# Layer with gated linear attention, RG-LRU, layer norms and gated feed-forward

A Trainium2 kernel in raw Bass, and a series of changes to it. Each change is traced through the code, then its result is given.

The kernel runs one layer over 1024 prompt and 64 sample tokens, with activations held as a high part and a low part so that each large product is three matmuls in `split_product`. SP streams weight pieces into `raw`, ACT makes the high copy, Pool makes the low one, and for the input projections PE multiplies into `ps[0]` to `ps[2]`, one bank per token chunk. ACT, DVE and PE share the other banks for the gates, the chunked attention (`scores`, `mask`, `attend`, `take`) and the feed-forward rows. Each engine has its own instruction stream, and counted semaphores such as `in_done`, `in_read`, `prep_ready` and `ln_z` order every hand-over. On DVE the helper `step` adds a wait where one instruction depends on an earlier one of the same engine.

## The inputs

The reference program's inputs, by name, type and shape:

~~~text
x_prompt: float32 [1, 1024, 1024]
x_sample: float32 [8, 8, 1024]
state_gla: float32 [1, 8, 4, 64, 128]
state_rglru: float32 [1, 8, 512]
state_conv: float32 [1, 8, 3, 512]
w_in: float32 [1, 1024, 2576]
gla_w_gate: float32 [1, 16, 256]
gla_b_gate: float32 [1, 256]
gla_norm_g: float32 [1, 128]
rg_conv_w: float32 [1, 4, 512]
rg_conv_b: float32 [1, 512]
rg_w_a: float32 [1, 8, 64, 64]
rg_b_a: float32 [1, 512]
rg_w_x: float32 [1, 8, 64, 64]
rg_b_x: float32 [1, 512]
rg_lambda: float32 [1, 512]
w_out: float32 [1, 1024, 1024]
ln1_g: float32 [1, 1024]
ln1_b: float32 [1, 1024]
ffn_w_gate: float32 [1, 1024, 2816]
ffn_w_up: float32 [1, 1024, 2816]
ffn_w_down: float32 [1, 2816, 1024]
ln2_g: float32 [1, 1024]
ln2_b: float32 [1, 1024]
~~~

## The kernel

This version passes the check below. Parts that the changes do not touch are left out, as marked.

~~~python
from contextlib import ExitStack
import concourse.bass as bass
from concourse import mybir
F32 = mybir.dt.float32
F32R = mybir.dt.float32r
ACT = mybir.ActivationFunctionType
ALU = mybir.AluOpType
P = 128
D = 1024
KC = D // P
TP = 1024
NB, LS = 8, 8
TS = NB * LS
T = TP + TS
NT = -(-T // P)
CH = [(0, 3 * P), (3 * P, 3 * P), (6 * P, T - 6 * P)]
CW = CH[0][1]
F = 2816
NF = F // P
NG = NF // 2
DK, DV, CHUNK = 64, 128, 64
STEPS = TP // P
RANK = 16
ZP = 32 + RANK
COL_Q, COL_G, COL_Z, COL_XR, COL_GR = 0, 1024, 1536, 1552, 2064
ALPHA = 2.0 ** 0.25
LN_EPS, RMS_EPS = 1e-5, 1e-6
N_XR, N_QKV, N_GR, N_G, N_WO, N_FFN = 1, 5, 13, 17, 21, 29
def tokens(i):
    return i * P, min(P, T - i * P)
def chunk_of(i):
    return i // 3
def out_bank(n):
    return n % 8 if n < NT else (7, 0, 1, 2)[(n - NT) % 4]
def units(last):
    return [(j, k) for k in range(3) for j in range(2)] if last else [(j, k) for j in range(2) for k in range(3)]
def turns_after(i):
    return range(2 * i - 2, 2 * i) if 0 < i < NT - 2 else range(2 * NT - 6, 2 * NT - 2) if i == NT - 1 else ()
DOWN = (0, 1, 2, 3, 4, 5, 8, 6, 7)
LN2 = (0, 1, 2, 3, 4, 5, 6, 8, 7)
LAST_DOWN = {2: (0, 1, 2), 4: (3, 4, 5), 5: (8, 6, 7)}
LAST_ROWS = {2: [(do, i) for i in (0, 1, 2) for do in ("take", "norm")],
             4: [("take", 3), ("norm", 3), ("take", 4), ("norm", 4), ("take", 5)],
             5: [("norm", 5), ("take", 8), ("take", 6), ("norm", 6), ("norm", 8), ("take", 7), ("norm", 7)]}
LAST_NORM = {2: (0, 1, 2), 4: (3, 4), 5: (5, 6, 8, 7)}
WO_EARLY = 4
Z_AFTER = (3, 6, NT - 1)
class Steps:
    def __init__(self, eng, sem):
        self.eng, self.sem, self.base, self.k = eng, sem, 0, 0
    def __call__(self, ins):
        ins.then_inc(self.sem, 1)
        self.k += 1
        self.eng.wait_ge(self.sem, self.base + self.k)
    def enter(self, i, per):
        self.saved, self.per = self.base + self.k, per
        self.base, self.k = i * per + self.saved, 0
    def leave(self, n):
        assert self.k == self.per, (self.k, self.per)
        self.base, self.k = self.saved + n * self.per, 0
def build(nc, x_prompt, x_sample, state_gla, state_rglru, state_conv, w_in, gla_w_gate, gla_b_gate,
# ... lines 62 to 65 left out
    with ctx:
        def at(name, shape, offset, dt=F32):
            return nc.alloc_sbuf_tensor_at(name, shape, dt, offset=BASE + offset)
        def sem(name):
            return ctx.enter_context(nc.semaphore(name))
        BASE = 16512
        TB = T * 4
        R_HIGH, R_LOW = 0, 8 * TB
        R_OHS = 16 * TB
        R_X = R_OHS + NT * 4096
        R_G = R_X + 32768
        R_RING = R_G + 45056
        R_RAW = R_RING + 4 * TB
        R_CONST = R_RAW + 8192
# ... lines 80 to 140 left out
        def const(name, shape):
            size = 4
            for s in shape[1:]:
                size *= s
            out = at(name, shape, c_at[0])
            c_at[0] += -(-size // 32) * 32
            return out
# ... lines 148 to 168 left out
        assert c_at[0] <= 229344 - BASE, c_at[0] - (229344 - BASE)
        st_in = at("st_in", [P, 4, 32], R_OHS + 8 * TB)
        st_out = at("st_out", [P, 4, 36], R_OHS + 8 * TB + 512)
        st_rows = at("st_rows", [36, 512], R_X)
        par_rows = at("par_rows", [35, P], R_X + 2048)
        ps = [ctx.enter_context(nc.psum_tensor(f"ps{b}", [P, 512], F32)) for b in range(8)]
        x_loaded = [sem(f"x_loaded{i}") for i in range(NT)]
        raw_loaded = [sem("raw_loaded0"), sem("raw_loaded1")]
        params_loaded, gw_loaded, state_loaded = sem("params_loaded"), sem("gw_loaded"), sem("state_loaded")
        gla_state_loaded, ln1_loaded, ln2_loaded = sem("gla_state_loaded"), sem("ln1_loaded"), sem("ln2_loaded")
        out_stored, states_stored = sem("out_stored"), sem("states_stored")
        ident_made, consts_made, gw_zeroed = sem("ident_made"), sem("consts_made"), sem("gw_zeroed")
        turned, turned_high, turned_low = sem("turned"), sem("turned_high"), sem("turned_low")
# ... lines 182 to 185 left out
        states_back, states_rows = sem("states_back"), sem("states_rows")
        dve_step, act_step, pool_step = sem("dve_step"), sem("act_step"), sem("pool_step")
        lam_abs, lam_ready = sem("lam_abs"), sem("lam_ready")
        conv_ready, gates_done, gates_read = sem("conv_ready"), sem("gates_done"), sem("gates_read")
        decay_ready, room_ready, root_ready, h_ready = sem("decay_ready"), sem("room_ready"), sem("root_ready"), sem("h_ready")
        d_ready, exp_ready, prep_ready = sem("d_ready"), sem("exp_ready"), sem("prep_ready")
        a_done, b_done, tok_ready, sc_ready, o_ready = (sem(n) for n in ("a_done", "b_done", "tok_ready", "sc_ready", "o_ready"))
        vb_ready, kv_done, kv_read = sem("vb_ready"), sem("kv_done"), sem("kv_read")
        gx_ready, poly_ready, tanh_ready, gelu_done = (sem(n) for n in ("gx_ready", "poly_ready", "tanh_ready", "gelu_done"))
        sq_ready, ms_done, rs_ready, o_normed, sg_ready, yg_ready = (
            sem(n) for n in ("sq_ready", "ms_done", "rs_ready", "o_normed", "sg_ready", "yg_ready"))
        y_high, yr_high, y_low, y_low2 = sem("y_high"), sem("yr_high"), sem("y_low"), sem("y_low2")
        op_done, op_read = sem("op_done"), sem("op_read")
# ... lines 199 to 211 left out
        ys_v = y_sample.rearrange("b t d -> (b t) d")
        def raw3(n, c=KC):
            return raw[n % 2][:, :].rearrange("p (c n) -> p c n", c=c)
        block = ctx.enter_context(nc.Block())
        @block.sync
        def _(sp):
            def x_rows(i):
                return xp_v[i * P:(i + 1) * P, :] if i < NT - 1 else xs_v
            def piece(n, slot, src, dst=None, reused=True):
                if reused:
                    sp.wait_ge(w_low, n - 1)
                sp.dma_start(raw3(slot) if dst is None else dst, src).then_inc(raw_loaded[slot % 2], 16)
            def w_in_tile(col):
                return w_in_v[:, :, bass.ds(col, P)]
            sp.dma_start(x_in[:, 0, :], x_rows(0)).then_inc(x_loaded[0], 16)
            piece(0, 0, w_in_v[:, :, COL_Z:COL_Z + RANK], raw[0][:, 0:KC * RANK].rearrange("p (c n) -> p c n", c=KC),
                  reused=False)
            for i in range(1, 4):
                sp.dma_start(x_in[:, i, :], x_rows(i)).then_inc(x_loaded[i], 16)
            piece(1, 1, w_in_tile(COL_XR), reused=False)
            for i in range(4, NT):
                w = tokens(i)[1]
                sp.dma_start(x_in[0:w, i, :], x_rows(i)).then_inc(x_loaded[i], 16)
            for n in range(2, 5):
                piece(n, n, w_in_tile(COL_XR + (n - 1) * P))
            sp.wait_ge(gw_zeroed, 1)
            for c in range(4):
                for m, w in enumerate((rg_w_a, rg_w_x)):
# ... lines 240 to 250 left out
            for j in range(2):
                piece(N_G + j, N_G + j, w_in_tile(COL_G + j * P))
            sp.wait_ge(states_rows, 1)
            sp.dma_start(conv_p[0, 0], st_rows[0:3, :]).then_inc(states_stored, 16)
            sp.dma_start(conv_s.rearrange("l b w c -> (l b w) c"), st_rows[3:27, :]).then_inc(states_stored, 16)
            sp.dma_start(rg_p[0], st_rows[27:28, :]).then_inc(states_stored, 16)
            sp.dma_start(rg_s[0], st_rows[28:36, :]).then_inc(states_stored, 16)
            for j in range(2, 4):
                piece(N_G + j, N_G + j, w_in_tile(COL_G + j * P))
            sp.wait_ge(kv_read, STEPS + 2)
            sp.dma_start(gla_p[0, 0].rearrange("(p q) d v -> (q d) p v", q=2), s_p[:, :, :]).then_inc(states_stored, 16)
            for p in range(2):
                sp.dma_start(gla_s[0, :, 2 * p:2 * p + 2].rearrange("b q d v -> (q d) b v"),
# ... lines 264 to 275 left out
            def ffn_pieces(g):
                for j in range(2):
                    for m in range(2):
                        k = 3 * j + m
                        piece(g * 6 + (N_FFN + k), N_FFN + k, w_gu_v[m][:, :, bass.ds(g * 256 + j * P, P)])
                    k = 3 * j + 2
                    piece(g * 6 + (N_FFN + k), N_FFN + k, w_dn_v[bass.ds(g * 256 + j * P, P), :],
                          raw[(N_FFN + k) % 2][:, :])
# ... lines 284 to 308 left out
            def low(n, slot, dst, src):
                pool.wait_ge(w_high, n + 1)
                pool.tensor_tensor(dst[0], src, dst[1].bitcast(F32), ALU.subtract).then_inc(w_low, 1)
            def ring_low(n, slot):
                low(n, slot, (wl[slot % 2][:, :, :], wh[slot % 2][:, :, :]), raw3(slot))
# ... lines 314 to 364 left out
            def wo_low(m):
                q, b = m % 4, m // 4
                low(N_WO + m, N_WO + m, (wo_l[b][:, 2 * q:2 * q + 2, :], wo_h[b][:, 2 * q:2 * q + 2, :]),
                    raw3(N_WO + m, 2))
# ... lines 369 to 377 left out
            def affine(r, i, ln, base, cols=slice(0, D)):
                w = tokens(i)[1]
                pool.wait_ge(ln_scaled, base + r + 1)
                pool.tensor_tensor(rows[0:w, i, cols], rows[0:w, i, cols], ln[0:w, 1, cols], ALU.add).then_inc(ln_done, 1)
            def ffn_low(g, k):
                j, m = k // 3, k % 3
                if m < 2:
                    low(g * 6 + (N_FFN + k), N_FFN + k, (gu_l[m][j][:, :, :], gu_h[m][j][:, :, :]), raw3(N_FFN + k))
                else:
                    low(g * 6 + (N_FFN + k), N_FFN + k, (wd_l[j][:, :], wd_h[j][:, :]), raw[(N_FFN + k) % 2][:, :])
# ... lines 388 to 404 left out
        def _(act):
            step = Steps(act, act_step)
            def turn_high(n):
                i, g = n // 2, n % 2
                t0, w = tokens(i % NT)
                act.wait_ge(turned, n + 1)
                act.activation(act_h[:, 4 * g:4 * g + 4, t0:t0 + w],
                               ps[3 + n % 4][:, :].rearrange("p (c t) -> p c t", c=4)[:, :, 0:w],
                               ACT.Copy).then_inc(turned_high, 1)
            def high(n, slot, dst, src, uses):
                act.wait_ge(raw_loaded[slot % 2], uses)
                act.activation(dst, src, ACT.Copy).then_inc(w_high, 1)
            def loads(n, slot):
                return (n - slot % 2) * 8 + 16
            def ring_high(n, slot):
                act.wait_ge(in_done, n * 3 - 3)
                high(n, slot, wh[slot % 2][:, :, :], raw3(slot), loads(n, slot))
            def read(n, k, out):
                act.wait_ge(in_done, n * 3 + (k + 1))
                act.activation(out, ps[k][:, 0:CH[k][1]], ACT.Copy).then_inc(in_read, 1)
            high(0, 0, wh[0][:, :, 0:RANK], raw[0][:, 0:KC * RANK].rearrange("p (c n) -> p c n", c=KC), 16)
            for n in range(2 * NT):
                turn_high(n)
                if n == 7:
                    high(1, 1, wh[1][:, :, :], raw3(1), 16)
            for k, (c0, cn) in enumerate(CH):
                act.wait_ge(in_done, k + 1)
                act.activation(z[:, c0:c0 + cn], ps[k][0:ZP, 0:cn], ACT.Copy).then_inc(in_read, 1)
            ring_high(2, 2)
            act.wait_ge(states_read, 1)
# ... lines 435 to 443 left out
            act.wait_ge(lam_abs, 1)
            act.activation(e0[:, :], e0[:, :], ACT.Exp, scale=-1.0).then_inc(lam_ready, 1)
            step(act.activation(soft[:, :, :], soft[:, :, :], ACT.Exp, scale=-1.0))
            act.activation(soft[:, :, :], soft[:, :, :], ACT.Ln, bias=1.0).then_inc(soft_ready, 1)
# ... lines 448 to 452 left out
            def rg_tanh(i, k):
                c0, cn = CH[k]
                if k == 0:
                    act.wait_ge(h_ready, i + 1)
                act.wait_ge(gates_done, i * 3 + (k + 1))
                act.activation(t1[:, c0:c0 + cn], ps[3][:, 0:cn], ACT.Tanh, bias=cur[:, 0:1], scale=0.5)
                act.activation(t2[:, c0:c0 + cn], ps[4][:, 0:cn], ACT.Tanh, bias=cur[:, 1:2],
# ... lines 460 to 463 left out
                def tile(j, k):
                    c0, cn = CH[k]
                    read(n + j, k, dst[:, bass.ds(i * 2 + j, 1), c0:c0 + cn])
# ... lines 467 to 488 left out
            def exps(s):
                w = tokens(s)[1]
                t0 = tokens(s)[0]
                act.wait_ge(d_ready, s + 1)
                act.activation(een[:, :, 0:w], een[:, :, 0:w], ACT.Exp, scale=1 / 16)
                act.activation(enb[:, :, 0:w], cum[:, :, t0:t0 + w], ACT.Exp, scale=-1 / 16)
                act.activation(eb[:, :, 0:w], cum[:, :, t0:t0 + w], ACT.Exp, scale=1 / 16).then_inc(exp_ready, 1)
            def to_tokens(s):
                w = tokens(s)[1]
                act.wait_ge(a_done, s + 1)
                act.activation(k2t[s % 2][0:w, :], ps[4][0:w, 0:2 * P], ACT.Copy)
                act.activation(vt[s % 2][0:w, :], ps[5][0:w, :], ACT.Copy).then_inc(tok_ready, 1)
            def gelu_tanh(m):
                w = CH[m % 3][1]
                act.wait_ge(poly_ready, m + 1)
                act.activation(gt[m % 2][:, 0:w], gt[m % 2][:, 0:w], ACT.Tanh,
                               scale=0.7978845608028654).then_inc(tanh_ready, 1)
# ... lines 506 to 527 left out
            def wo_high(m):
                q, b = m % 4, m // 4
                n = N_WO + m
                high(n, n, wo_h[b][:, 2 * q:2 * q + 2, :], raw3(n, 2), loads(n, n))
            for h in range(4):
# ... lines 533 to 547 left out
                for k, (c0, cn) in enumerate(CH):
                    u = 3 * h + k
                    if u >= 2:
                        act.wait_ge(yg_ready, u - 1)
                    act.wait_ge(in_done, n * 3 + k + 1)
                    act.activation(sg[u % 2][:, 0:cn], ps[k][:, 0:cn], ACT.Silu).then_inc(sg_ready, 1)
                    if h == 3:
                        new = range(3 * k, 3 * k + 3)
                        for i in new:
                            t0, w = tokens(i)
                            act.activation(act_h[:, 4:8, t0:t0 + w], xr[:, :, t0:t0 + w], ACT.Copy).then_inc(yr_high, 1)
                        act.wait_ge(yg_ready, u + 1)
                        for i in new:
                            t0, w = tokens(i)
                            act.activation(act_h[:, 0:4, t0:t0 + w], qk[:, :, t0:t0 + w], ACT.Copy).then_inc(y_high, 1)
                if h < 2:
                    ring_high(n + 2, n + 2)
            for m in range(WO_EARLY, 8):
                wo_high(m)
            def ln_scale(r, i, base):
                w = tokens(i)[1]
                m = mv[r % 2]
                act.wait_ge(var_ready, base + r + 1)
                act.activation(m[0:w, 1:2], m[0:w, 1:2], ACT.Sqrt).then_inc(std_ready, 1)
                act.wait_ge(std_ready, base + r + 1)
                act.wait_ge(ln_z, base + r + 1)
                for cols in (slice(0, D),) if base + r < 2 * NT - 1 else (slice(0, 512), slice(512, D)):
                    act.activation(rows[0:w, i, cols], rows[0:w, i, cols], ACT.Copy, scale=m[0:w, 1:2]).then_inc(ln_scaled, 1)
            def ffn_high(g, k):
                j, m = k // 3, k % 3
                n = g * 6 + (N_FFN + k)
                if m < 2:
                    high(n, N_FFN + k, gu_h[m][j][:, :, :], raw3(N_FFN + k), loads(n, N_FFN + k))
                else:
                    high(n, N_FFN + k, wd_h[j][:, :], raw[(N_FFN + k) % 2][:, :], loads(n, N_FFN + k))
# ... lines 583 to 594 left out
            def silu(g, u, k):
                cn = CH[k][1]
                act.wait_ge(gate_done, g * 6 + (u + 1))
                act.activation(sl[u % 2][:, 0:cn], ps[u % 2][:, 0:cn], ACT.Silu).then_inc(silu_ready, 1)
            def hidden_high(g, u, j, k):
                c0, cn = CH[k]
                act.wait_ge(hid_ready, g * 6 + (u + 1))
                act.activation(hid[j][:, c0:c0 + cn], hf[u % 2][:, 0:cn], ACT.Copy).then_inc(hid_high, 1)
            def ffn(g, first=False, last=False):
                for u, (j, k) in enumerate(units(last)):
                    silu(g, u, k)
# ... lines 606 to 631 left out
        def _(dve):
            step = Steps(dve, dve_step)
            def turn_low(n):
                i, g = n // 2, n % 2
                t0, w = tokens(i % NT)
                dve.wait_ge(turned_high, n + 1)
                dve.tensor_tensor(act_l[:, 4 * g:4 * g + 4, t0:t0 + w],
                                  ps[3 + n % 4][:, :].rearrange("p (c t) -> p c t", c=4)[:, :, 0:w],
                                  act_h[:, 4 * g:4 * g + 4, t0:t0 + w].bitcast(F32),
                                  ALU.subtract).then_inc(turned_low, 1)
# ... lines 642 to 679 left out
            def sample(tile, a, b):
                return tile.rearrange("p (b t) -> p b t", b=NB)[:, :, a:b]
# ... lines 682 to 705 left out
            def rg_decay(ch):
# ... lines 707 to 710 left out
                step(dve.scalar_tensor_tensor(out=tn[:, :], in0=tn[:, :], scalar=2.0, in1=tn[:, :],
                                              op0=ALU.subtract, op1=ALU.mult))
                dve.tensor_scalar(tn[:, :], tn[:, :], 0.0, None, ALU.min).then_inc(room_ready, 1)
                step(dve.scalar_tensor_tensor(out=t2[:, :], in0=t2[:, :], scalar=1.0, in1=xc[:, :],
                                              op0=ALU.add, op1=ALU.mult))
            def rg_scan(ch):
                one = bass.ds(ch, 1)
                x_t = xr[:, one, :].rearrange("p o t -> p (o t)")
                dve.tensor_copy(st_out[:, one, 0:3], xr[:, one, TP - 3:TP])
                dve.tensor_copy(st_out[:, one, 3:27].rearrange("p o (b w) -> p (o b) w", w=3), sample(x_t[:, TP:T], LS - 3, LS))
                dve.wait_ge(root_ready, ch + 1)
                step(dve.scalar_tensor_tensor(out=t2[:, :], in0=t2[:, :], scalar=0.5, in1=tn[:, :],
                                              op0=ALU.mult, op1=ALU.mult))
                first_a, first_u = sample(t1[:, TP:T], 0, 1), sample(t2[:, TP:T], 0, 1)
                h0 = st_in[:, one, 24:32].rearrange("p o (b w) -> p (o b) w", w=1)
                tmp = tn[:, 0:NB].rearrange("p (b w) -> p b w", w=1)
# ... lines 727 to 731 left out
                dve.tensor_copy(st_out[:, one, 28:36].rearrange("p o (b w) -> p (o b) w", w=1),
                                sample(x_t[:, TP:T], LS - 1, LS)).then_inc(h_ready, 1)
            for k in range(3):
                rg_conv(0, k)
# ... lines 736 to 745 left out
            dve.wait_ge(h_ready, 5)
            def spread(s):
                t0, w = tokens(s)
                c = CHUNK if s < STEPS else LS
                b = cum[:, :, t0:t0 + w].rearrange("p a (n c) -> p a n c", c=c)
                dve.tensor_tensor(een[:, :, 0:w].rearrange("p a (n c) -> p a n c", c=c),
                                  b[:, :, :, c - 1:c].broadcast_to([P, 2, w // c, c]), b,
                                  ALU.subtract).then_inc(d_ready, 1)
            def prep(s):
                t0, w = tokens(s)
                b = s % 2
                c = CHUNK if s < STEPS else LS
                if s >= 2:
                    dve.wait_ge(b_done, s - 1)
                dve.wait_ge(exp_ready, s + 1)
                for q in range(2):
                    r = slice(64 * q, 64 * q + 64)
                    dve.scalar_tensor_tensor(out=qe[b][r, :, q, 0:w], in0=qk[r, 0:2, t0:t0 + w], scalar=DK ** -0.5,
                                             in1=eb[r, :, 0:w], op0=ALU.mult, op1=ALU.mult)
                dve.tensor_tensor(ke[b][:, :, 0:w], qk[:, 2:4, t0:t0 + w], enb[:, :, 0:w], ALU.mult)
                dve.tensor_copy(dec[b][:, :, 0:w // c], eb[:, :, c - 1:w:c])
                if s < STEPS:
                    dve.tensor_tensor(ka[b][:, :, :], qk[:, 2:4, t0:t0 + 64], een[:, :, 0:64], ALU.mult)
                    step(dve.tensor_tensor(k2[b][:, :, 64:128], qk[:, 2:4, t0 + 64:t0 + 128], een[:, :, 64:128], ALU.mult))
                    for q in range(2):
                        r = slice(64 * q, 64 * q + 64)
                        dve.tensor_tensor(qi[b][r, :, q, :], qe[b][r, :, q, 64:128],
                                          dec[b][r, :, 0:1].broadcast_to([64, 2, 64]), ALU.mult)
                    dve.tensor_tensor(k2[b][:, :, 0:64], ka[b][:, :, :],
                                      dec[b][:, :, 1:2].broadcast_to([P, 2, 64]), ALU.mult).then_inc(prep_ready, 1)
                else:
                    dve.tensor_tensor(k2[b][:, :, 0:w], qk[:, 2:4, t0:t0 + w], een[:, :, 0:w],
                                      ALU.mult).then_inc(prep_ready, 1)
            def mask(s):
                b = s % 2
                dve.wait_ge(a_done, s + 1)
                if s < STEPS:
# ... lines 783 to 785 left out
                    dve.tensor_tensor(sc[b][64:128, :, 64:128], p3[64:128, :, 64:128],
                                      causal[64:128, 64:128].rearrange("p (o c) -> p o c", o=1).broadcast_to([64, 4, 64]),
                                      ALU.mult).then_inc(sc_ready, 1)
                else:
                    dve.tensor_tensor(sc[b][0:TS, :, 0:TS], ps[3][0:TS, :].rearrange("p (h c) -> p h c", h=4)[:, :, 0:TS],
                                      smask[:, :].rearrange("p (o c) -> p o c", o=1).broadcast_to([TS, 4, TS]),
                                      ALU.mult).then_inc(sc_ready, 1)
            def take(s):
                t0, w = tokens(s)
                b = s % 2
                if s < STEPS:
                    step(dve.tensor_tensor(dec2[:, :], dec[b][:, :, 0], dec[b][:, :, 1], ALU.mult))
                dve.wait_ge(b_done, s + 1)
                dve.tensor_copy(qk[:, :, t0:t0 + w], ps[6][:, :].rearrange("p (h c) -> p h c", h=4)[:, :, 0:w]
                                ).then_inc(o_ready, 1)
                if s < STEPS:
                    for p in range(2):
# ... lines 803 to 805 left out
            def gelu(m):
                c, (c0, cn) = m // 3, CH[m % 3]
                a, b = gx[m % 2][:, 0:cn], gt[m % 2][:, 0:cn]
                dve.wait_ge(tanh_ready, m + 1)
                step(dve.scalar_tensor_tensor(out=b, in0=b, scalar=1.0, in1=a, op0=ALU.add, op1=ALU.mult))
                dve.scalar_tensor_tensor(out=xr[:, c, c0:c0 + cn], in0=b, scalar=0.5, in1=xr[:, c, c0:c0 + cn],
                                         op0=ALU.mult, op1=ALU.mult).then_inc(gelu_done, 1)
            def spread_v(h):
                if h == 0:
                    dve.wait_ge(tok_ready, STEPS + 1)
                elif h >= 2:
                    dve.wait_ge(kv_done, h - 1)
                dve.tensor_tensor(vb[h % 2][0:TS, :, :],
                                  vt[STEPS % 2][0:TS, h * DV:(h + 1) * DV].rearrange("p (o v) -> p o v", o=1).broadcast_to([TS, NB, DV]),
                                  bmask[:, :].rearrange("p (b o) -> p b o", o=1).broadcast_to([TS, NB, DV]),
                                  ALU.mult).then_inc(vb_ready, 1)
            spread(0)
            prep(0)
            def sample_state(p):
                dve.wait_ge(kv_done, 2 * p + 2)
                for e in range(NB):
                    ins = dve.scalar_tensor_tensor(
                        out=s_s[:, p, e, :], in0=s_s[:, p, e, :], scalar=dec[STEPS % 2][:, p, e:e + 1],
                        in1=ps[3 if e < 4 else 7][:, (e % 4) * DV:(e % 4 + 1) * DV], op0=ALU.mult, op1=ALU.add)
                ins.then_inc(kv_read, 1)
            for m in range(12):
                if m >= 2:
                    gelu(m - 2)
                if m + 1 <= STEPS:
                    if m:
                        dve.wait_ge(prep_ready, m + 1)
                    spread(m + 1)
# ... lines 838 to 854 left out
            for h in range(4):
# ... lines 856 to 859 left out
                for k, (c0, cn) in enumerate(CH):
                    u = 3 * h + k
                    dve.wait_ge(sg_ready, u + 1)
                    dve.tensor_tensor(qk[:, h, c0:c0 + cn], qk[:, h, c0:c0 + cn], sg[u % 2][:, 0:cn],
                                      ALU.mult).then_inc(yg_ready, 1)
# ... lines 865 to 870 left out
            def out_read(i, half):
                w = tokens(i)[1]
                n = half * NT + i
                dve.wait_ge(x_loaded[i], 32)
                dve.wait_ge(op_done, n + 1)
                r = rows[0:w, i, half * 512:half * 512 + 512]
# ... lines 877 to 879 left out
            def norm(r, i, base, src, ln):
                w = tokens(i)[1]
                if base + r >= 2:
                    dve.wait_ge(ln_scaled, base + r - 1)
                st, m = stats[r % 2], mv[r % 2]
                for half in range(2):
                    ins = dve.bn_stats(st[0:w, half, :], src[half])
                step(ins)
                step(dve.bn_aggr(m[0:w, 0:2], st[0:w, :, :]))
                step(dve.tensor_scalar(m[0:w, 1:2], m[0:w, 1:2], LN_EPS, None, ALU.add))
                dve.reciprocal(m[0:w, 1:2], m[0:w, 1:2]).then_inc(var_ready, 1)
                if base == 0 or i < NT - 1:
                    pieces = [(rows[0:w, i, :], rows[0:w, i, :], ln[0:w, 0, :])]
                else:
                    pieces = [(rows[0:w, i, 512 * q:512 * q + 512], src[q], ln[0:w, 0, 512 * q:512 * q + 512]) for q in range(2)]
                for out, x, g in pieces:
                    ins = dve.scalar_tensor_tensor(out=out, in0=x, scalar=m[0:w, 0:1], in1=g,
                                                   op0=ALU.subtract, op1=ALU.mult)
                ins.then_inc(ln_z, 1)
            def halves(i):
                w = tokens(i)[1]
                return [rows[0:w, i, 512 * q:512 * q + 512] for q in range(2)]
# ... lines 902 to 905 left out
            for i in range(NT):
# ... lines 907 to 909 left out
                for n in turns_after(i):
                    turn_low(2 * NT + n)
            def down_rows(g, i):
                for half in range(2):
                    n = 2 * DOWN.index(i) + half
                    dve.wait_ge(down_done, g * (2 * NT) + (n + 1))
                    r = rows[:, i, half * 512:half * 512 + 512]
                    dve.scalar_tensor_tensor(out=r, in0=r, scalar=res[:, bass.ds(g, 1)], in1=ps[4 + n % 4][:, :],
                                             op0=ALU.mult, op1=ALU.add).then_inc(down_read, 1)
            def last_norm(i):
                dve.wait_ge(down_read, (NG - 1) * (2 * NT) + 2 * DOWN.index(i) + 2)
                if i == NT - 1:
                    dve.wait_ge(fold_done, 1)
                norm(LN2.index(i), i, NT, [ps[q][0:TS, :] for q in range(2)] if i == NT - 1 else halves(i), ln2)
            def ffn(g, first=False, last=False):
                for u, (j, k) in enumerate(units(last)):
# ... lines 926 to 935 left out
                        ins = dve.tensor_tensor(hid[j][:, T:T + TS], hf[u % 2][:, prompt:cn],
                                                hid[j][:, TP:T].bitcast(F32), ALU.subtract)
                    ins.then_inc(hid_low, 1)
                    if first and u == 0:
                        turn_low(4 * NT - 2)
                        turn_low(4 * NT - 1)
                    if last and u in LAST_DOWN:
                        for do, i in LAST_ROWS[u]:
                            down_rows(g, i) if do == "take" else last_norm(i)
                if not last:
                    for i in DOWN:
                        down_rows(g, i)
            ffn(0, first=True)
            with dve.Fori(1, NG - 1) as g:
                ffn(g)
            dve.wait_ge(ln2_loaded, 32)
            ffn(NG - 1, last=True)
            dve.wait_ge(ln_scaled, 2 * NT + 1)
            half = rows[:, LN2[-1], 512:D]
            dve.tensor_tensor(half, half, ln2[:, 1, 512:D], ALU.add).then_inc(ln_done_v, 1)
        @block.tensor
        def _(pe):
            def turn(n, rows_t, w):
                g = n % 2
                if n >= 4:
                    pe.wait_ge(turned_low, n - 3)
                for c in range(4):
                    f = (4 * g + c) * P
                    ins = pe.transpose(ps[3 + n % 4][:, c * P:c * P + w], rows_t[0:w, f:f + P], ident[0:w, 0:w])
                ins.then_inc(turned, 1)
            def split_product(out, terms):
                last = len(terms) - 1
                for c, (sh, sl_, mh, ml) in enumerate(terms):
                    pe.matmul(out, sh, mh, start=(c == 0), stop=False)
                    pe.matmul(out, sh, ml, start=False, stop=False)
                    ins = pe.matmul(out, sl_, mh, start=False, stop=(c == last))
                return ins
            def project(n, slot, k, bank_read, count):
                c0, cn = CH[k]
                if k == 0:
                    pe.wait_ge(w_low, n + 1)
                pe.wait_ge(bank_read, count)
                split_product(ps[k][:, 0:cn],
                              [(wh[slot % 2][:, c, :], wl[slot % 2][:, c, :],
                                act_h[:, c, c0:c0 + cn], act_l[:, c, c0:c0 + cn]) for c in range(KC)]
                              ).then_inc(in_done, 1)
            pe.wait_ge(ident_made, 1)
            for i in range(NT):
                w = tokens(i)[1]
                pe.wait_ge(x_loaded[i], 16)
                for g in range(2):
                    turn(2 * i + g, x_in[:, i, :], w)
                if i in Z_AFTER:
                    k = Z_AFTER.index(i)
                    pe.wait_ge(turned_low, 2 * (3 * k + 3))
                    c0, cn = CH[k]
                    if k == 0:
                        pe.wait_ge(w_low, 1)
                    for c in range(KC):
                        pe.matmul(ps[k][0:ZP, 0:cn], wh[0][:, c, 0:ZP], act_h[:, c, c0:c0 + cn], start=(c == 0), stop=False)
                        ins = pe.matmul(ps[k][0:ZP, 0:cn], wh[0][:, c, 0:ZP], act_l[:, c, c0:c0 + cn],
                                        start=False, stop=(c == KC - 1))
                    ins.then_inc(in_done, 1)
            pe.wait_ge(state_loaded, 32)
            pe.wait_ge(params_loaded, 16 * 9)
# ... lines 1001 to 1003 left out
            ins.then_inc(states_turned, 1)
            pe.wait_ge(in_read, 3)
            pe.wait_ge(states_read, 1)
            for u in range(6):
# ... lines 1008 to 1010 left out
                    pe.wait_ge(zg_read, 1)
                pe.matmul(ps[3 + u % 5][:, 0:cn], wgate[:, p, :], z[:, c0:c0 + cn], start=True, stop=True
                          ).then_inc(zg_done, 1)
            with pe.Fori(0, 2) as i:
                for j in range(2):
                    for k in range(3):
                        n = i * 2 + (N_XR + j)
                        project(n, N_XR + j, k, in_read, n * 3 + (k - 2))
            pe.wait_ge(zg_read, 6)
            def gates(ch, k):
                c0, cn = CH[k]
                pe.wait_ge(conv_ready, ch * 3 + (k + 1))
                if k:
                    pe.wait_ge(gates_read, ch * 3 + k)
                pe.matmul(ps[3][:, 0:cn], gw[:, 0, :], xc[:, c0:c0 + cn], start=True, stop=True)
                pe.matmul(ps[4][:, 0:cn], gw[:, 1, :], xc[:, c0:c0 + cn], start=True, stop=True).then_inc(gates_done, 1)
            with pe.Fori(0, 4) as i:
                n = i * 2 + N_QKV
                for k in range(3):
                    project(n, N_QKV, k, in_read, n * 3 + (k - 2))
                    gates(i, k)
                for k in range(3):
                    project(n + 1, N_QKV + 1, k, in_read, n * 3 + (k + 1))
            def scores(s):
                t0, w = tokens(s)
                b = s % 2
                if s:
                    pe.wait_ge(tok_ready, s)
                for h in range(4):
                    pe.transpose(ps[5][0:w, h * DV:(h + 1) * DV], v[:, h, t0:t0 + w], ident[:, :])
                pe.wait_ge(prep_ready, s + 1)
                if s:
                    pe.wait_ge(sc_ready, s)
                p3 = ps[3][:, :].rearrange("p (h c) -> p h c", h=4)
                for p in range(2):
                    heads = slice(2 * p, 2 * p + 2)
                    if s < STEPS:
                        pe.matmul(p3[0:64, heads, 0:64], ke[b][:, p, 0:64], qe[b][:, p, :, 0:64], start=True, stop=True)
                        pe.matmul(p3[0:64, heads, 64:128], ka[b][:, p, :], qe[b][:, p, :, 64:128], start=True, stop=True)
                        pe.matmul(p3[64:128, heads, 64:128], ke[b][:, p, 64:128], qe[b][:, p, :, 64:128],
                                  start=True, stop=True)
                    else:
                        pe.matmul(p3[0:w, heads, 0:w], ke[b][:, p, 0:w], qe[b][:, p, :, 0:w], start=True, stop=True)
                for p in range(2):
                    ins = pe.transpose(ps[4][0:w, p * P:(p + 1) * P], k2[b][:, p, 0:w], ident[:, :])
                ins.then_inc(a_done, 1)
            def attend(s):
                w = tokens(s)[1]
                b = s % 2
                pe.wait_ge(sc_ready, s + 1)
                pe.wait_ge(tok_ready, s + 1)
                if s:
                    pe.wait_ge(o_ready, s)
                    pe.wait_ge(kv_read, s)
                if s == STEPS:
                    pe.wait_ge(gla_state_loaded, 32)
                for h in range(4):
                    pe.matmul(ps[6][:, h * P:h * P + w], vt[b][0:w, h * DV:(h + 1) * DV], sc[b][0:w, h, 0:w],
                              start=(h == 0), stop=False)
                o = ps[6][:, :].rearrange("p (h c) -> p h c", h=4)
                for p in range(2):
                    heads = slice(2 * p, 2 * p + 2)
                    if s < STEPS:
                        pe.matmul(o[:, heads, 0:64], s_p[:, p, :], qe[b][:, p, :, 0:64], start=False, stop=False)
                        ins = pe.matmul(o[:, heads, 64:128], s_p[:, p, :], qi[b][:, p, :, :], start=False, stop=(p == 1))
                    else:
                        for e in range(NB):
                            t = slice(e * LS, (e + 1) * LS)
                            ins = pe.matmul(o[:, heads, t], s_s[:, p, e, :], qe[b][:, p, :, t], start=False,
                                            stop=(p == 1 and e == NB - 1))
                if s < STEPS:
                    for h in range(4):
                        p, q = h // 2, h % 2
                        ins = pe.matmul(ps[7][64 * q:64 * q + 64, p * DV:(p + 1) * DV],
                                        k2t[b][:, h * DK:(h + 1) * DK], vt[b][:, h * DV:(h + 1) * DV],
                                        start=True, stop=True)
                ins.then_inc(b_done, 1)
            def sample_kv(h):
                p, q = h // 2, h % 2
                pe.wait_ge(vb_ready, h + 1)
                if h == 2:
                    pe.wait_ge(kv_read, STEPS + 1)
                for e, bank in enumerate((3, 7)):
                    ins = pe.matmul(ps[bank][64 * q:64 * q + 64, :], k2t[STEPS % 2][0:TS, h * DK:(h + 1) * DK],
                                    vb[h % 2][0:TS, 4 * e:4 * e + 4, :], start=True, stop=True)
                ins.then_inc(kv_done, 1)
            for m in range(12):
                n = N_GR + m // 3
                if m < 3:
                    project(n, n, m, in_read, n * 3 + (m - 2))
                else:
                    project(n, n, m % 3, gx_ready, m - 2)
                if m <= STEPS:
                    scores(m)
                if 1 <= m <= STEPS + 1:
                    attend(m - 1)
                if m == STEPS + 1:
                    for c in range(4):
# ... lines 1109 to 1113 left out
            def mean_square(h):
                pe.wait_ge(sq_ready, h + 1)
                if h:
                    pe.wait_ge(rs_ready, h)
                for k, (c0, cn) in enumerate(CH):
                    pe.matmul(ps[3 + k][:, 0:cn], ones[:, :], sq[:, c0:c0 + cn], start=True, stop=True
                              ).then_inc(ms_done, 1)
            for h in range(4):
                for k in range(3):
                    if h == 0:
                        project(N_G, N_G, k, gx_ready, 10 + k)
                    else:
                        project(N_G + h, N_G + h, k, sg_ready, 3 * (h - 1) + k + 1)
                    if k == 0 and h == 0:
                        pe.wait_ge(states_rows, 1)
                        pe.wait_ge(kv_read, STEPS + 2)
                        mean_square(0)
                    if k == 2 and h < 3:
                        mean_square(h + 1)
            for half in range(2):
                pe.wait_ge(w_low, N_WO + 4 * half + 4)
                for i in range(NT):
                    t0, w = tokens(i)
                    n = half * NT + i
                    if n < 3:
                        pe.wait_ge(sg_ready, 10 + n)
                    if half == 0:
                        pe.wait_ge(y_low, i + 1)
# ... lines 1142 to 1144 left out
                    elif n >= NT:
                        pe.wait_ge(op_read, NT if n < NT + 4 else n - 3)
                    split_product(ps[out_bank(n)][0:w, :],
                                  [(act_h[:, c, t0:t0 + w], act_l[:, c, t0:t0 + w], wo_h[half][:, c, :], wo_l[half][:, c, :])
                                   for c in range(KC)]).then_inc(op_done, 1)
                    if half and 2 <= i < NT - 1:
                        pe.wait_ge(ln_done, i - 1)
                        for g in range(2):
                            turn(2 * NT + 2 * (i - 2) + g, rows[:, i - 2, :], tokens(i - 2)[1])
            def down(g, i, first, hidden):
                t0 = i * P
                if i == 0:
                    pe.wait_ge(w_low, g * 6 + (N_FFN + 6))
                pe.wait_ge(hid_low, hidden)
                for half in range(2):
# ... lines 1160 to 1213 left out
_INS = ["x_prompt", "x_sample", "state_gla", "state_rglru", "state_conv", "w_in", "gla_w_gate", "gla_b_gate",
        "gla_norm_g", "rg_conv_w", "rg_conv_b", "rg_w_a", "rg_b_a", "rg_w_x", "rg_b_x", "rg_lambda", "w_out",
        "ln1_g", "ln1_b", "ffn_w_gate", "ffn_w_up", "ffn_w_down", "ln2_g", "ln2_b"]
_OUTS = [(1, 1024, 1024), (8, 8, 1024), (1, 1, 4, 64, 128), (1, 1, 512), (1, 1, 3, 512),
         (1, 8, 4, 64, 128), (1, 8, 512), (1, 8, 3, 512)]
def kernel(**inputs):
# ... lines 1220 to 1224 left out
    for name in _INS:
        a = _np.ascontiguousarray(inputs[name])
        arrays[f"in_{name}"] = a
        args.append(nc.dram_tensor(f"in_{name}", a.shape, mybir.dt.from_np(a.dtype), kind="ExternalInput").ap())
    for i, shape in enumerate(_OUTS):
        args.append(nc.dram_tensor(f"out_{i}", shape, F32, kind="ExternalOutput").ap())
# ... lines 1231 to 1234 left out
~~~

## The check

Each version is built for the chip and then run in the instruction-level simulator with its race detector on. The run must end, and the outputs must be finite and agree with the reference within bounds. A version can fail by a data race (a PSUM bank conflict among them), a semaphore race, a deadlock, NaN or inf, wrong values, a read of memory that it has not written, or a refusal by the build. The simulator fills memory that was never written with NaN and refuses most reads of bytes that still belong to an earlier tile.

## Change 1, to the kernel above

~~~diff
--- before.py
+++ after.py
@@ -974,7 +974,15 @@
                 c0, cn = CH[k]
                 if k == 0:
                     pe.wait_ge(w_low, n + 1)
-                pe.wait_ge(bank_read, count)
+                if not isinstance(n, int) or n >= 1:
+                    if isinstance(n, int) and n > N_GR:
+                        m = 3 * (n - 1 - N_GR) + k
+                        if m < 12:
+                            pe.wait_ge(gx_ready, m + 1)
+                        else:
+                            pe.wait_ge(sg_ready, m - 12 + 1)
+                    else:
+                        pe.wait_ge(in_read, n * 3 + (k - 2))
                 split_product(ps[k][:, 0:cn],
                               [(wh[slot % 2][:, c, :], wl[slot % 2][:, c, :],
                                 act_h[:, c, c0:c0 + cn], act_l[:, c, c0:c0 + cn]) for c in range(KC)]
~~~

The change makes `project` choose its own bank wait on `in_read`, `gx_ready` or `sg_ready` from `n` and `k`, in place of the `bank_read` and `count` arguments. Two things are to be checked: whether each derived threshold is reached only after the last reader of `ps[k]` has finished, and whether the `n` of the `Fori` loops takes the `in_read` branch with the right count.

`read` ends each copy out of `ps[k]` with `.then_inc(in_read, 1)`. The three `z` copies raise it to 3, so the copy of product n, chunk k is increment 3n + k + 1, and that of product n - 1 is 3n + k - 2, the number in the `else` branch. For n = 14 to 16 the derived `m` is the caller's m - 3, so `gx_ready` is awaited at m - 2. For n = 17 it is 9 + k, and the wait is 10 + k. Both equal the `count` that those calls pass. For n = 17 + h with h from 1, `m - 12 + 1` is 3(h - 1) + k + 1, the increment of `sg_ready` by the Silu that reads chunk k of head h - 1.

The loops cover n = 1 to 4 and 5 to 12. A symbolic n makes `isinstance(n, int)` false, which passes the first test and fails the second, so it waits on `in_read` at `n * 3 + (k - 2)`. A plain integer up to 12 would also fail `n > N_GR`, as N_GR is 13, and n = 13 itself lands there too. Every call waits on the semaphore and count that its arguments name.

Verdict: it passes the check.

Result: the version passed the check.

## Change 2, on top of change 1

This one passes the check and is taken as given; some later changes start from it.

~~~diff
--- before.py
+++ after.py
@@ -25,7 +25,7 @@
 COL_Q, COL_G, COL_Z, COL_XR, COL_GR = 0, 1024, 1536, 1552, 2064
 ALPHA = 2.0 ** 0.25
 LN_EPS, RMS_EPS = 1e-5, 1e-6
-N_XR, N_QKV, N_GR, N_G, N_WO, N_FFN = 1, 5, 13, 17, 21, 29
+N_Z, N_XR, N_QKV, N_GR, N_G, N_WO, N_FFN = 0, 1, 5, 13, 17, 21, 29
 def tokens(i):
     return i * P, min(P, T - i * P)
 def chunk_of(i):
@@ -217,18 +217,17 @@
         def _(sp):
             def x_rows(i):
                 return xp_v[i * P:(i + 1) * P, :] if i < NT - 1 else xs_v
-            def piece(n, slot, src, dst=None, reused=True):
-                if reused:
+            def piece(n, slot, src, dst=None):
+                if not isinstance(n, int) or n >= 2:
                     sp.wait_ge(w_low, n - 1)
                 sp.dma_start(raw3(slot) if dst is None else dst, src).then_inc(raw_loaded[slot % 2], 16)
             def w_in_tile(col):
                 return w_in_v[:, :, bass.ds(col, P)]
             sp.dma_start(x_in[:, 0, :], x_rows(0)).then_inc(x_loaded[0], 16)
-            piece(0, 0, w_in_v[:, :, COL_Z:COL_Z + RANK], raw[0][:, 0:KC * RANK].rearrange("p (c n) -> p c n", c=KC),
-                  reused=False)
+            piece(0, 0, w_in_v[:, :, COL_Z:COL_Z + RANK], raw[0][:, 0:KC * RANK].rearrange("p (c n) -> p c n", c=KC))
             for i in range(1, 4):
                 sp.dma_start(x_in[:, i, :], x_rows(i)).then_inc(x_loaded[i], 16)
-            piece(1, 1, w_in_tile(COL_XR), reused=False)
+            piece(1, 1, w_in_tile(COL_XR))
             for i in range(4, NT):
                 w = tokens(i)[1]
                 sp.dma_start(x_in[0:w, i, :], x_rows(i)).then_inc(x_loaded[i], 16)
@@ -970,7 +969,7 @@
                     pe.matmul(out, sh, ml, start=False, stop=False)
                     ins = pe.matmul(out, sl_, mh, start=False, stop=(c == last))
                 return ins
-            def project(n, slot, k, bank_read, count):
+            def project(n, slot, k):
                 c0, cn = CH[k]
                 if k == 0:
                     pe.wait_ge(w_low, n + 1)
@@ -1022,8 +1021,7 @@
             with pe.Fori(0, 2) as i:
                 for j in range(2):
                     for k in range(3):
-                        n = i * 2 + (N_XR + j)
-                        project(n, N_XR + j, k, in_read, n * 3 + (k - 2))
+                        project(i * 2 + (N_XR + j), N_XR + j, k)
             pe.wait_ge(zg_read, 6)
             def gates(ch, k):
                 c0, cn = CH[k]
@@ -1031,24 +1029,24 @@
                 if k:
                     pe.wait_ge(gates_read, ch * 3 + k)
                 pe.matmul(ps[3][:, 0:cn], gw[:, 0, :], xc[:, c0:c0 + cn], start=True, stop=True)
-                pe.matmul(ps[4][:, 0:cn], gw[:, 1, :], xc[:, c0:c0 + cn], start=True, stop=True).then_inc(gates_done, 1)
+                for q in (0, 64):
+                    ins = pe.matmul(ps[4][q:q + 64, 0:cn], gw[q:q + 64, 1, q:q + 64], xc[q:q + 64, c0:c0 + cn],
+                                    start=True, stop=True)
+                ins.then_inc(gates_done, 1)
             with pe.Fori(0, 4) as i:
                 n = i * 2 + N_QKV
                 for k in range(3):
-                    project(n, N_QKV, k, in_read, n * 3 + (k - 2))
+                    project(n, N_QKV, k)
                     gates(i, k)
                 for k in range(3):
-                    project(n + 1, N_QKV + 1, k, in_read, n * 3 + (k + 1))
+                    project(n + 1, N_QKV + 1, k)
             def scores(s):
                 t0, w = tokens(s)
                 b = s % 2
-                if s:
-                    pe.wait_ge(tok_ready, s)
-                for h in range(4):
-                    pe.transpose(ps[5][0:w, h * DV:(h + 1) * DV], v[:, h, t0:t0 + w], ident[:, :])
                 pe.wait_ge(prep_ready, s + 1)
                 if s:
                     pe.wait_ge(sc_ready, s)
+                    pe.wait_ge(tok_ready, s)
                 p3 = ps[3][:, :].rearrange("p (h c) -> p h c", h=4)
                 for p in range(2):
                     heads = slice(2 * p, 2 * p + 2)
@@ -1060,7 +1058,9 @@
                     else:
                         pe.matmul(p3[0:w, heads, 0:w], ke[b][:, p, 0:w], qe[b][:, p, :, 0:w], start=True, stop=True)
                 for p in range(2):
-                    ins = pe.transpose(ps[4][0:w, p * P:(p + 1) * P], k2[b][:, p, 0:w], ident[:, :])
+                    pe.transpose(ps[4][0:w, p * P:(p + 1) * P], k2[b][:, p, 0:w], ident[:, :])
+                for h in range(4):
+                    ins = pe.transpose(ps[5][0:w, h * DV:(h + 1) * DV], v[:, h, t0:t0 + w], ident[:, :])
                 ins.then_inc(a_done, 1)
             def attend(s):
                 w = tokens(s)[1]
@@ -1103,11 +1103,7 @@
                                     vb[h % 2][0:TS, 4 * e:4 * e + 4, :], start=True, stop=True)
                 ins.then_inc(kv_done, 1)
             for m in range(12):
-                n = N_GR + m // 3
-                if m < 3:
-                    project(n, n, m, in_read, n * 3 + (m - 2))
-                else:
-                    project(n, n, m % 3, gx_ready, m - 2)
+                project(N_GR + m // 3, N_GR + m // 3, m % 3)
                 if m <= STEPS:
                     scores(m)
                 if 1 <= m <= STEPS + 1:
@@ -1128,10 +1124,7 @@
                               ).then_inc(ms_done, 1)
             for h in range(4):
                 for k in range(3):
-                    if h == 0:
-                        project(N_G, N_G, k, gx_ready, 10 + k)
-                    else:
-                        project(N_G + h, N_G + h, k, sg_ready, 3 * (h - 1) + k + 1)
+                    project(N_G + h, N_G + h, k)
                     if k == 0 and h == 0:
                         pe.wait_ge(states_rows, 1)
                         pe.wait_ge(kv_read, STEPS + 2)
~~~

## Change 3, to the kernel above

~~~diff
--- before.py
+++ after.py
@@ -39,9 +39,6 @@
 DOWN = (0, 1, 2, 3, 4, 5, 8, 6, 7)
 LN2 = (0, 1, 2, 3, 4, 5, 6, 8, 7)
 LAST_DOWN = {2: (0, 1, 2), 4: (3, 4, 5), 5: (8, 6, 7)}
-LAST_ROWS = {2: [(do, i) for i in (0, 1, 2) for do in ("take", "norm")],
-             4: [("take", 3), ("norm", 3), ("take", 4), ("norm", 4), ("take", 5)],
-             5: [("norm", 5), ("take", 8), ("take", 6), ("norm", 6), ("norm", 8), ("take", 7), ("norm", 7)]}
 LAST_NORM = {2: (0, 1, 2), 4: (3, 4), 5: (5, 6, 8, 7)}
 WO_EARLY = 4
 Z_AFTER = (3, 6, NT - 1)
@@ -172,6 +169,7 @@
         st_rows = at("st_rows", [36, 512], R_X)
         par_rows = at("par_rows", [35, P], R_X + 2048)
         ps = [ctx.enter_context(nc.psum_tensor(f"ps{b}", [P, 512], F32)) for b in range(8)]
+        x_half_loaded = sem("x_half_loaded")
         x_loaded = [sem(f"x_loaded{i}") for i in range(NT)]
         raw_loaded = [sem("raw_loaded0"), sem("raw_loaded1")]
         params_loaded, gw_loaded, state_loaded = sem("params_loaded"), sem("gw_loaded"), sem("state_loaded")
@@ -189,7 +187,8 @@
         conv_ready, gates_done, gates_read = sem("conv_ready"), sem("gates_done"), sem("gates_read")
         decay_ready, room_ready, root_ready, h_ready = sem("decay_ready"), sem("room_ready"), sem("root_ready"), sem("h_ready")
         d_ready, exp_ready, prep_ready = sem("d_ready"), sem("exp_ready"), sem("prep_ready")
-        a_done, b_done, tok_ready, sc_ready, o_ready = (sem(n) for n in ("a_done", "b_done", "tok_ready", "sc_ready", "o_ready"))
+        a_done, b_done, tok_ready, sc_ready, o_ready = (
+            sem(n) for n in ("a_done", "b_done", "tok_ready", "sc_ready", "o_ready"))
         vb_ready, kv_done, kv_read = sem("vb_ready"), sem("kv_done"), sem("kv_read")
         gx_ready, poly_ready, tanh_ready, gelu_done = (sem(n) for n in ("gx_ready", "poly_ready", "tanh_ready", "gelu_done"))
         sq_ready, ms_done, rs_ready, o_normed, sg_ready, yg_ready = (
@@ -223,7 +222,8 @@
                 sp.dma_start(raw3(slot) if dst is None else dst, src).then_inc(raw_loaded[slot % 2], 16)
             def w_in_tile(col):
                 return w_in_v[:, :, bass.ds(col, P)]
-            sp.dma_start(x_in[:, 0, :], x_rows(0)).then_inc(x_loaded[0], 16)
+            sp.dma_start(x_in[:, 0, 0:512], x_rows(0)[:, 0:512]).then_inc(x_half_loaded, 16)
+            sp.dma_start(x_in[:, 0, 512:D], x_rows(0)[:, 512:D]).then_inc(x_loaded[0], 16)
             piece(0, 0, w_in_v[:, :, COL_Z:COL_Z + RANK], raw[0][:, 0:KC * RANK].rearrange("p (c n) -> p c n", c=KC),
                   reused=False)
             for i in range(1, 4):
@@ -816,11 +816,10 @@
                 elif h >= 2:
                     dve.wait_ge(kv_done, h - 1)
                 dve.tensor_tensor(vb[h % 2][0:TS, :, :],
-                                  vt[STEPS % 2][0:TS, h * DV:(h + 1) * DV].rearrange("p (o v) -> p o v", o=1).broadcast_to([TS, NB, DV]),
+                                  vt[STEPS % 2][0:TS, h * DV:(h + 1) * DV].rearrange("p (o v) -> p o v", o=1)
+                                  .broadcast_to([TS, NB, DV]),
                                   bmask[:, :].rearrange("p (b o) -> p b o", o=1).broadcast_to([TS, NB, DV]),
                                   ALU.mult).then_inc(vb_ready, 1)
-            spread(0)
-            prep(0)
             def sample_state(p):
                 dve.wait_ge(kv_done, 2 * p + 2)
                 for e in range(NB):
@@ -828,6 +827,8 @@
                         out=s_s[:, p, e, :], in0=s_s[:, p, e, :], scalar=dec[STEPS % 2][:, p, e:e + 1],
                         in1=ps[3 if e < 4 else 7][:, (e % 4) * DV:(e % 4 + 1) * DV], op0=ALU.mult, op1=ALU.add)
                 ins.then_inc(kv_read, 1)
+            spread(0)
+            prep(0)
             for m in range(12):
                 if m >= 2:
                     gelu(m - 2)
@@ -891,7 +892,8 @@
                 if base == 0 or i < NT - 1:
                     pieces = [(rows[0:w, i, :], rows[0:w, i, :], ln[0:w, 0, :])]
                 else:
-                    pieces = [(rows[0:w, i, 512 * q:512 * q + 512], src[q], ln[0:w, 0, 512 * q:512 * q + 512]) for q in range(2)]
+                    pieces = [(rows[0:w, i, 512 * q:512 * q + 512], src[q], ln[0:w, 0, 512 * q:512 * q + 512])
+                              for q in range(2)]
                 for out, x, g in pieces:
                     ins = dve.scalar_tensor_tensor(out=out, in0=x, scalar=m[0:w, 0:1], in1=g,
                                                    op0=ALU.subtract, op1=ALU.mult)
@@ -939,9 +941,23 @@
                     if first and u == 0:
                         turn_low(4 * NT - 2)
                         turn_low(4 * NT - 1)
-                    if last and u in LAST_DOWN:
-                        for do, i in LAST_ROWS[u]:
-                            down_rows(g, i) if do == "take" else last_norm(i)
+                    if last and u == 2:
+                        for i in (0, 1, 2):
+                            down_rows(g, i)
+                            last_norm(i)
+                    if last and u == 4:
+                        for i in (3, 4):
+                            down_rows(g, i)
+                            last_norm(i)
+                        down_rows(g, 5)
+                    if last and u == 5:
+                        last_norm(5)
+                        down_rows(g, 8)
+                        down_rows(g, 6)
+                        last_norm(6)
+                        last_norm(8)
+                        down_rows(g, 7)
+                        last_norm(7)
                 if not last:
                     for i in DOWN:
                         down_rows(g, i)
@@ -982,8 +998,11 @@
             pe.wait_ge(ident_made, 1)
             for i in range(NT):
                 w = tokens(i)[1]
-                pe.wait_ge(x_loaded[i], 16)
                 for g in range(2):
+                    if i == 0 and g == 0:
+                        pe.wait_ge(x_half_loaded, 16)
+                    else:
+                        pe.wait_ge(x_loaded[i], 16)
                     turn(2 * i + g, x_in[:, i, :], w)
                 if i in Z_AFTER:
                     k = Z_AFTER.index(i)
~~~

The change loads the first tile of `x_in` as two half-width DMAs, the first on a new semaphore `x_half_loaded`, writes out the `LAST_ROWS` sequence inline, and moves `spread(0)` and `prep(0)` below `sample_state`. Two things are to be checked: whether `turn(0)` reads only columns covered by `x_half_loaded`, and whether the inline `down_rows` and `last_norm` calls keep the order of `DOWN` and `LN2`.

`turn` reads columns `f:f + P` with `f = (4 * g + c) * P` and c from 0 to 3. For i = 0 and g = 0 these are columns 0 to 511, exactly what the DMA into `x_in[:, 0, 0:512]` writes, and PE waits for `x_half_loaded` at 16. For g = 1 they are columns 512 to 1023, which the second DMA writes and `x_loaded[0]` at 16 covers. Each count of 16 comes from one DMA alone, and the Trainium skill's DMA page says that the full 16 means all its data has landed. `x_loaded[0]` still gets 16 here, so the later wait for 32 keeps its meaning.

At u = 2, 4 and 5 `down_rows` runs on 0, 1, 2, then 3, 4, 5, then 8, 6, 7: the order of `DOWN`. `last_norm` runs on 0, 1, 2, then 3, 4, then 5, 6, 8, 7: the order of `LN2`. Each tile is taken before it is normalised, so every `down_read` wait is met.

`spread(0)` and `prep(0)` move past a `def`, which issues nothing. They still run once, ahead of the loop over m.

Verdict: it passes the check.

Result: the version passed the check.

## Change 4, on top of change 2

~~~diff
--- before.py
+++ after.py
@@ -415,12 +415,16 @@
                 act.activation(dst, src, ACT.Copy).then_inc(w_high, 1)
             def loads(n, slot):
                 return (n - slot % 2) * 8 + 16
-            def ring_high(n, slot):
-                act.wait_ge(in_done, n * 3 - 3)
+            def ring_high(n, slot, wait=True):
+                if wait:
+                    act.wait_ge(in_done, n * 3 - 3)
                 high(n, slot, wh[slot % 2][:, :, :], raw3(slot), loads(n, slot))
-            def read(n, k, out):
+            def read(n, k, out, fn=ACT.Copy, also=None):
+                c0, cn = CH[k]
                 act.wait_ge(in_done, n * 3 + (k + 1))
-                act.activation(out, ps[k][:, 0:CH[k][1]], ACT.Copy).then_inc(in_read, 1)
+                ins = act.activation(out, ps[k][:, 0:cn], fn)
+                ins.then_inc(in_read, 1)
+                return ins
             high(0, 0, wh[0][:, :, 0:RANK], raw[0][:, 0:KC * RANK].rearrange("p (c n) -> p c n", c=KC), 16)
             for n in range(2 * NT):
                 turn_high(n)
@@ -887,7 +891,7 @@
                 step(dve.bn_aggr(m[0:w, 0:2], st[0:w, :, :]))
                 step(dve.tensor_scalar(m[0:w, 1:2], m[0:w, 1:2], LN_EPS, None, ALU.add))
                 dve.reciprocal(m[0:w, 1:2], m[0:w, 1:2]).then_inc(var_ready, 1)
-                if base == 0 or i < NT - 1:
+                if r == i:
                     pieces = [(rows[0:w, i, :], rows[0:w, i, :], ln[0:w, 0, :])]
                 else:
                     pieces = [(rows[0:w, i, 512 * q:512 * q + 512], src[q], ln[0:w, 0, 512 * q:512 * q + 512]) for q in range(2)]
@@ -1029,10 +1033,7 @@
                 if k:
                     pe.wait_ge(gates_read, ch * 3 + k)
                 pe.matmul(ps[3][:, 0:cn], gw[:, 0, :], xc[:, c0:c0 + cn], start=True, stop=True)
-                for q in (0, 64):
-                    ins = pe.matmul(ps[4][q:q + 64, 0:cn], gw[q:q + 64, 1, q:q + 64], xc[q:q + 64, c0:c0 + cn],
-                                    start=True, stop=True)
-                ins.then_inc(gates_done, 1)
+                pe.matmul(ps[4][:, 0:cn], gw[:, 1, :], xc[:, c0:c0 + cn], start=True, stop=True).then_inc(gates_done, 1)
             with pe.Fori(0, 4) as i:
                 n = i * 2 + N_QKV
                 for k in range(3):
~~~

The change adds optional parameters to `ring_high` and `read`, tests `r == i` in `norm`, and restores the full-width `ps[4]` matmul in `gates`. Two things are to be checked: whether `norm` gets a `src` with the right row data, and one `ln_z` increment, wherever `r` differs from `i`, and whether `read` still raises `in_read` exactly once after each read of `ps[k]`.

In `last_norm` r is `LN2.index(i)`, which differs from i only for tile 8 (r = 7) and tile 7 (r = 8). In every call, the first layer norm's included, `bn_stats` takes the row's statistics from the two halves in `src`, so `src` holds the tile's row. Tile 8 keeps `ps[0]` and `ps[1]` as `src`, in the two-piece form that it had. Tile 7 now takes that form with `halves(7)`, the two 512-column slices of its own row, after a `down_read` wait that covers all 18 counts of the last group. The loop over `pieces` rebinds `ins`, and one `ins.then_inc(ln_z, 1)` follows it, so the count for r = 8 is 18, what `ln_scale` awaits. It stands on the second piece, and the Trainium skill's PSUM page calls VectorE's queue strict FIFO.

`read` waits for `in_done`, issues one activation over `ps[k][:, 0:cn]` with cn = `CH[k][1]`, and raises `in_read` once. Calls with three arguments leave `fn` at `ACT.Copy`, and `also` is unused. Product n, chunk k is still increment 3n + k + 1, which `project` counts on. `ring_high` keeps its wait by default.

The full `ps[4]` matmul is the kernel's printed line, and raises `gates_done` once.

Verdict: it passes the check.

Result: the version passed the check.

## Change 5, on top of change 3

This one passes the check and is taken as given; a later change starts from it.

~~~diff
--- before.py
+++ after.py
@@ -572,7 +572,8 @@
                 act.wait_ge(std_ready, base + r + 1)
                 act.wait_ge(ln_z, base + r + 1)
                 for cols in (slice(0, D),) if base + r < 2 * NT - 1 else (slice(0, 512), slice(512, D)):
-                    act.activation(rows[0:w, i, cols], rows[0:w, i, cols], ACT.Copy, scale=m[0:w, 1:2]).then_inc(ln_scaled, 1)
+                    act.activation(rows[0:w, i, cols], rows[0:w, i, cols], ACT.Copy,
+                                   scale=m[0:w, 1:2]).then_inc(ln_scaled, 1)
             def ffn_high(g, k):
                 j, m = k // 3, k % 3
                 n = g * 6 + (N_FFN + k)
@@ -717,7 +718,8 @@
                 one = bass.ds(ch, 1)
                 x_t = xr[:, one, :].rearrange("p o t -> p (o t)")
                 dve.tensor_copy(st_out[:, one, 0:3], xr[:, one, TP - 3:TP])
-                dve.tensor_copy(st_out[:, one, 3:27].rearrange("p o (b w) -> p (o b) w", w=3), sample(x_t[:, TP:T], LS - 3, LS))
+                dve.tensor_copy(st_out[:, one, 3:27].rearrange("p o (b w) -> p (o b) w", w=3),
+                                sample(x_t[:, TP:T], LS - 3, LS))
                 dve.wait_ge(root_ready, ch + 1)
                 step(dve.scalar_tensor_tensor(out=t2[:, :], in0=t2[:, :], scalar=0.5, in1=tn[:, :],
                                               op0=ALU.mult, op1=ALU.mult))
@@ -892,8 +894,7 @@
                 if base == 0 or i < NT - 1:
                     pieces = [(rows[0:w, i, :], rows[0:w, i, :], ln[0:w, 0, :])]
                 else:
-                    pieces = [(rows[0:w, i, 512 * q:512 * q + 512], src[q], ln[0:w, 0, 512 * q:512 * q + 512])
-                              for q in range(2)]
+                    pieces = [(rows[0:w, i, 512 * q:512 * q + 512], src[q], ln[0:w, 0, 512 * q:512 * q + 512]) for q in range(2)]
                 for out, x, g in pieces:
                     ins = dve.scalar_tensor_tensor(out=out, in0=x, scalar=m[0:w, 0:1], in1=g,
                                                    op0=ALU.subtract, op1=ALU.mult)
~~~

## Change 6, on top of change 5

~~~diff
--- before.py
+++ after.py
@@ -818,10 +818,11 @@
                 elif h >= 2:
                     dve.wait_ge(kv_done, h - 1)
                 dve.tensor_tensor(vb[h % 2][0:TS, :, :],
-                                  vt[STEPS % 2][0:TS, h * DV:(h + 1) * DV].rearrange("p (o v) -> p o v", o=1)
-                                  .broadcast_to([TS, NB, DV]),
+                                  vt[STEPS % 2][0:TS, h * DV:(h + 1) * DV].rearrange("p (o v) -> p o v", o=1).broadcast_to([TS, NB, DV]),
                                   bmask[:, :].rearrange("p (b o) -> p b o", o=1).broadcast_to([TS, NB, DV]),
                                   ALU.mult).then_inc(vb_ready, 1)
+            spread(0)
+            prep(0)
             def sample_state(p):
                 dve.wait_ge(kv_done, 2 * p + 2)
                 for e in range(NB):
@@ -894,7 +895,8 @@
                 if base == 0 or i < NT - 1:
                     pieces = [(rows[0:w, i, :], rows[0:w, i, :], ln[0:w, 0, :])]
                 else:
-                    pieces = [(rows[0:w, i, 512 * q:512 * q + 512], src[q], ln[0:w, 0, 512 * q:512 * q + 512]) for q in range(2)]
+                    pieces = [(rows[0:w, i, 512 * q:512 * q + 512], src[q], ln[0:w, 0, 512 * q:512 * q + 512])
+                              for q in range(2)]
                 for out, x, g in pieces:
                     ins = dve.scalar_tensor_tensor(out=out, in0=x, scalar=m[0:w, 0:1], in1=g,
                                                    op0=ALU.subtract, op1=ALU.mult)
~~~

The change adds calls to `spread(0)` and `prep(0)` ahead of `sample_state` and rewraps expressions in `spread_v` and `norm`. Two things are to be checked: whether `d_ready` and `prep_ready` reach `s + 1` only once step `s` has written its `een`, `ke` and `k2`, and whether every write of `een` by `spread` is ordered against the in-place Exp in `exps`.

`spread` ends in `.then_inc(d_ready, 1)` and `prep` in `.then_inc(prep_ready, 1)`. The version it starts from calls both for step 0 below `sample_state`, and that pair stays, so step 0 runs twice. Both semaphores then reach 2 with nothing of step 1 written: `exps(1)` can take step 0's differences, and `scores(1)` can read an unwritten `ke[1]`.

The second `spread(0)` writes `een` after `dve.wait_ge(exp_ready, s + 1)` in the first `prep(0)`, so after the Exp of `exps(0)`, and after the `step` on `k2[b][:, :, 64:128]`, which covers the reads of `een`. That write is ordered.

The second `prep(0)` is not. In the first, the `qi[b][r, :, q, :]` products read `qe[0]` after that `step`, and no wait on a DVE instruction follows them. With s = 0 the `b_done` wait is skipped, and `exp_ready` at 1 already holds. The new write of `qe[0]` is unordered against those reads: a data race. It is met first, because it directly follows the second `spread(0)`, while `scores(1)` needs the end of this `prep` and `exps(1)` rewrites `eb` only in its third activation.

Verdict: it fails with a data race.

Result: the version failed with a data race.

~~~text
RaceCondition: Single-core race (core 0)
WRITE(qe0_83) without proper synchronization with prior op READ(qe0_83) which is DVE instruction #194, but this WRITE is only synchronized with DVE instructions through #193.
Prior Instruction I-2058 : DVE TensorTensor wait:S[dve_step]>=83 out=[dt.float32@qi0_85_set:[[256, 64], [128, 2], [1, 64]]] in=[dt.float32@qe0_83_set+64:[[512, 64], [256, 2], [1, 64]], dt.float32@dec0_142_set:[[16, 64], [8, 2], [0, 64]]] op=AluOpType.mult 
[cut]
~~~

## Change 7, on top of change 2

~~~diff
--- before.py
+++ after.py
@@ -415,12 +415,16 @@
                 act.activation(dst, src, ACT.Copy).then_inc(w_high, 1)
             def loads(n, slot):
                 return (n - slot % 2) * 8 + 16
-            def ring_high(n, slot):
-                act.wait_ge(in_done, n * 3 - 3)
+            def ring_high(n, slot, wait=True):
+                if wait:
+                    act.wait_ge(in_done, n * 3 - 3)
                 high(n, slot, wh[slot % 2][:, :, :], raw3(slot), loads(n, slot))
-            def read(n, k, out):
+            def read(n, k, out, fn=ACT.Copy, also=None):
+                c0, cn = CH[k]
                 act.wait_ge(in_done, n * 3 + (k + 1))
-                act.activation(out, ps[k][:, 0:CH[k][1]], ACT.Copy).then_inc(in_read, 1)
+                ins = act.activation(out, ps[k][:, 0:cn], fn)
+                ins.then_inc(in_read, 1)
+                return ins
             high(0, 0, wh[0][:, :, 0:RANK], raw[0][:, 0:KC * RANK].rearrange("p (c n) -> p c n", c=KC), 16)
             for n in range(2 * NT):
                 turn_high(n)
@@ -887,7 +891,7 @@
                 step(dve.bn_aggr(m[0:w, 0:2], st[0:w, :, :]))
                 step(dve.tensor_scalar(m[0:w, 1:2], m[0:w, 1:2], LN_EPS, None, ALU.add))
                 dve.reciprocal(m[0:w, 1:2], m[0:w, 1:2]).then_inc(var_ready, 1)
-                if base == 0 or i < NT - 1:
+                if r == i:
                     pieces = [(rows[0:w, i, :], rows[0:w, i, :], ln[0:w, 0, :])]
                 else:
                     pieces = [(rows[0:w, i, 512 * q:512 * q + 512], src[q], ln[0:w, 0, 512 * q:512 * q + 512]) for q in range(2)]
~~~

The change gives `ring_high` and `read` optional parameters with defaults, returns the instruction from `read`, and selects the single-piece form in `norm` by `r == i`. Two things are to be checked: whether each `norm` call with `r` unlike `i` has a `src` that holds the tile's current row, and whether `ring_high` by default still waits on `in_done` before overwriting `wh`.

`last_norm` passes r = `LN2.index(i)`: equal to i for tiles 0 to 6, 7 for tile 8, 8 for tile 7. In the first layer norm r equals i for tiles 0 to 5, since PE turns tile `i - 2` once `ln_done` is `i - 1`, and in every call `bn_stats` takes the row's statistics from the two halves in `src`. Tile 8 was in the two-piece form already. Tile 7 enters it with `halves(7)`, views of `rows[0:w, 7, ...]` for columns 0:512 and 512:1024. `last_norm` has waited for `down_read` at 2 * 8 + 2 = 18 within the last group, so both halves of tile 7 have been updated. Each piece reads and writes its own half with the matching half of `ln`, and `ln_z` rises once.

`ring_high` has `wait=True`, and calls such as `ring_high(2, 2)` pass two arguments, so `act.wait_ge(in_done, n * 3 - 3)` still comes before the copy into `wh[slot % 2]`. That slot last held piece n - 2, whose three products end at `in_done` = 3(n - 2) + 3 = 3n - 3. `read` still issues one `ACT.Copy` from `ps[k]` with one `in_read` increment, and returning `ins` adds no instruction.

Verdict: it passes the check.

Result: the version passed the check.
